# A change to a kernel

A Trainium2 kernel in Tile for eight cores. Each change is traced through the code before it is run; then its result is given, and at the end why.

## The inputs

From the reference program:

~~~python
D_MODEL = 1024
BATCH = 1
SEQ = 512
DEPTH = 2
DEC_BATCH = 1
DEC_SEQ = 512
PAST_LEN = 128
GRID_W = 64
QBLK = 128
N_MEM = 256
EPS = 1e-6
ROPE_THETA = 10000.0
A_HEADS = 8
A_KV_HEADS = 2
A_GROUP = A_HEADS // A_KV_HEADS
A_DIM = 64
B_HEADS = 4
B_DIM = 64
B_VDIM = 2 * B_DIM
A_Q = A_HEADS * A_DIM
A_KV = A_KV_HEADS * A_DIM
B_QK = B_HEADS * 2 * B_DIM
B_V = B_HEADS * B_VDIM
EVEN_IN = A_Q + 2 * A_KV + 2 * B_QK + B_V
EVEN_MIX = A_HEADS * A_DIM + B_HEADS * B_VDIM
C_HEADS = 16
C_Q_RANK = 384
C_KV_RANK = 256
C_NOPE = 64
C_ROPE = 32
C_VDIM = 64
ODD_IN = C_Q_RANK + C_KV_RANK + C_ROPE
C_MIX = C_HEADS * C_VDIM
X_HEADS = 4
X_DIM = D_MODEL // X_HEADS
D_FF = ((-(-8 * D_MODEL // 3) + 255) // 256) * 256
N_EVEN = (DEPTH + 1) // 2
N_ODD = DEPTH // 2
kernel_name = 'hybrid_gqa_diff_mla_encoder'
~~~

The reference program's inputs, by name, type and shape, before any split over the cores:

~~~text
x_prompt: bfloat16 [1, 512, 1024]
x_sample: bfloat16 [1, 512, 1024]
mem_prompt: bfloat16 [1, 256, 1024]
mem_sample: bfloat16 [1, 256, 1024]
norm_mix: bfloat16 [2, 1024]
e_w_in: bfloat16 [1, 1024, 2304]
e_q_norm: bfloat16 [1, 64]
e_k_norm: bfloat16 [1, 64]
e_lam_q1: bfloat16 [1, 64]
e_lam_k1: bfloat16 [1, 64]
e_lam_q2: bfloat16 [1, 64]
e_lam_k2: bfloat16 [1, 64]
e_subln: bfloat16 [1, 128]
e_w_out: bfloat16 [1, 1024, 1024]
o_w_in: bfloat16 [1, 1024, 672]
o_q_norm: bfloat16 [1, 384]
o_kv_norm: bfloat16 [1, 256]
o_w_uq: bfloat16 [1, 384, 1536]
o_w_ukv: bfloat16 [1, 256, 2048]
o_w_out: bfloat16 [1, 1024, 1024]
norm_cross: bfloat16 [2, 1024]
norm_mem: bfloat16 [2, 1024]
w_cq: bfloat16 [2, 1024, 1024]
w_ckv: bfloat16 [2, 1024, 2048]
w_co: bfloat16 [2, 1024, 1024]
norm_ffn: bfloat16 [2, 1024]
w_gu: bfloat16 [2, 1024, 5632]
w_down: bfloat16 [2, 2816, 1024]
final_norm: bfloat16 [1024]
~~~

## The kernel

This version passes the check below. Parts that the changes do not touch are left out, as marked.

~~~python
import contextlib
import functools
import math
import numpy as np
from concourse import mybir, bass
from concourse.masks import make_identity
from concourse.libnrt import (
    TRN2_NUM_CORES_PER_NODE as NODE,
    PhysicalAddress,
    get_dma_mask_from_physical,
    logical_to_physical_core_id,
)
BF = mybir.dt.bfloat16
F16 = mybir.dt.float16
F32 = mybir.dt.float32
AL = mybir.AluOpType
AF = mybir.ActivationFunctionType
AX = mybir.AxisListType
EPS = 1e-6
def input_shard_spec():
    return {
        "o_w_uq": (None, None, ("core_b", "hbm")),
        "o_w_ukv": (None, None, ("core_b", "hbm")),
        "w_down": (None, "hbm", None),
    }
@functools.cache
def plan(group, node_id_4, include_self):
# ... lines 28 to 31 left out
    for lg, ps in enumerate(phys_of):
# ... lines 33 to 44 left out
    return tuple(progs[p] for p in range(NODE))
def exchange(tc, group, src_of, dst_of, out, include_self=True):
    exchange_pieces(tc, group, [(src_of, dst_of, out)], include_self)
def exchange_pieces(tc, group, pieces, include_self=True):
    same = plan(group, 0, include_self) == plan(group, 1, include_self)
    nw = group if include_self else group - 1
    per = 16 // nw
    with tc.collective(
        replica_groups=[list(range(8))], shared_outs=[o for _, _, o in pieces], sems=len(pieces),
        alternate_barrier_sems=True
    ) as cc:
        for arm in tc.SwitchCoreId([mybir.EngineType.Pool], n=NODE if same else 4 * NODE):
            rank, writes = plan(group, arm.node_id_4 & 1, include_self)[arm.pa.phys]
            for r, (src_of, dst_of, out) in zip(cc.sems, pieces):
                tr = []
                for q, pd, m in writes:
                    pa = PhysicalAddress.from_phys(pd)
                    tr.append(
                        bass.RemoteDMATransfer(
                            dma_engine_mask=m,
                            srcs=[src_of(q)],
                            dsts=[bass.Dst(dst_of(rank), rid=pa.rid, pnc=pa.pnc, write_sem=r.sem)],
                        )
                    )
                cc.remote_dma_fused(tr)
        for r, (src_of, dst_of, out) in zip(cc.sems, pieces):
            cc.wait_inc(r, per * nw, acquire=[out])
# ... lines 72 to 95 left out
def rope_tables():
    S, GW = 512, 64
    f = (np.float32(10000.0) ** (-np.arange(16, dtype=np.float32) / np.float32(16))).astype(np.float32)
    r = np.repeat(np.arange(S // GW, dtype=np.float32), GW)
    c = np.tile(np.arange(GW, dtype=np.float32), S // GW)
    ax = np.concatenate([r[:, None] * f, c[:, None] * f], axis=-1).astype(np.float32)
    lin = (np.arange(S, dtype=np.float32)[:, None] * f).astype(np.float32)
    return ax, lin
class InOrder:
    def __init__(self, tc, eng):
        self.tc, self.eng = tc, eng
    def __getattr__(self, name):
        f = getattr(self.eng, name)
        def call(*a, **k):
            return self.tc.keep_in_program_order(f(*a, **k))
        return call
def kernel(tc, ins, outs):
    nc = tc.nc
    V, A, P, T, SY = nc.vector, nc.scalar, nc.gpsimd, InOrder(tc, nc.tensor), nc.sync
    V2, A2 = InOrder(tc, nc.vector), InOrder(tc, nc.scalar)
# ... lines 116 to 119 left out
    sc_mla = np.float32(96.0 ** -0.5)
# ... lines 121 to 123 left out
    cT4 = nc.inline_tensor((np.tile(cT, (4, 1)) * sc_mla).astype(np.float32), name="cos_t4")
    sT4 = nc.inline_tensor((np.tile(sT, (4, 1)) * sc_mla).astype(np.float32), name="sin_t4")
# ... lines 126 to 137 left out
    ):
        stage = contextlib.ExitStack()
        ep = stage.enter_context(tc.sbuf_pool(name="e", bufs=1))
        def zt(shape, dt, name):
            return e0.tile(shape, dt, name=name)
        def pt(shape, dt, name):
            return cp.tile(shape, dt, name=name)
        def ct(shape, dt, name):
            return ep.tile(shape, dt, name=name)
        def rt(shape, dt, name, bufs=2, tag=None):
            return rp.tile(shape, dt, name=name, tag=tag or name, bufs=bufs)
        def et(shape, dt, name, bufs=2):
            return ep.tile(shape, dt, name=name, tag=name, bufs=bufs)
        def w8():
            return wp.tile([128, 4096], BF, name="w8", tag="w8")
        def mm_t(name="mm"):
            return pp.tile([128, 512], F32, name=name, tag="mm", bufs=4)
        def tp_t(shape, dt, tag="tp"):
            return pp.tile(shape, dt, name=tag, tag=tag, bufs=2)
# ... lines 157 to 162 left out
        A.dma_start(out=gv0[:], in_=ins["norm_mix"][:, :].rearrange("l (a b) -> (l a) b", b=128))
        for r0, n in ((0, "norm_mem"), (16, "norm_cross"), (32, "norm_ffn")):
            A.dma_start(out=gv[r0:r0 + 16, :], in_=ins[n][:, :].rearrange("l (a b) -> (l a) b", b=128))
        def x_load(n):
            v = ins[n][0].rearrange("(t p) d -> p t d", p=128)
            for c in range(4):
                SY.dma_start(out=xs[:, :, c * 256:(c + 1) * 256], in_=v[:, :, c * 256:(c + 1) * 256])
# ... lines 170 to 183 left out
        mhalf = pt([128, 4], F32, "mhalf")
# ... lines 185 to 196 left out
        def load_in(cols):
            for dst, n, off in cols:
                w_, d0 = (wa, dst) if dst < 384 else (wb, dst - 384)
                SY.dma_start(out=w_[:, :, d0:d0 + n], in_=ew[:, :, bass.ds(off, n)])
# ... lines 201 to 203 left out
        def wload(src, n_a, n_c):
            t = w8()
            v = t[:, 0:n_a * n_c].rearrange("p (a c) -> p a c", a=n_a)
            if guard[0]:
                pin(P.memset(t[:, 0:1], 0.0))
                guard[0] = False
            st = 2 if n_a == 8 else 1
            for a in range(0, n_a, st):
                SY.dma_start(out=v[:, a:a + st], in_=src[:, a:a + st])
            return v
# ... lines 214 to 222 left out
        def load_ckv(l):
            src = ins["w_ckv"][l].rearrange("(a p) c -> p a c", p=128)
            v = ct([128, 8, 512], BF, f"wckv{l}")
            SY.dma_start(out=v[:, :, 0:256], in_=src[:, :, bass.ds(j * 256, 256)])
            SY.dma_start(out=v[:, :, 256:512], in_=src[:, :, bass.ds(1024 + j * 256, 256)])
            return v
# ... lines 229 to 233 left out
        def load_sq(ap):
            v = ap.rearrange("(a p) c -> p a c", p=128)
            return [wload(v[:, 0:4, :], 4, 1024), wload(v[:, 4:8, :], 4, 1024)]
        def load_ffn(l):
            gu = ins["w_gu"][l].rearrange("(a p) c -> p a c", p=128)
            par = pid % 2
            gus = []
            for c0, n in ((0, 512), (512, 512), (1024, 384)):
                g = wload(gu[:, :, bass.ds(par * 1408 + c0, n)], 8, n)
                u = wload(gu[:, :, bass.ds(2816 + par * 1408 + c0, n)], 8, n)
                gus.append((g, u))
            dn = ins["w_down"][l].rearrange("(a p) c -> p a c", p=128)
            dns = [wload(dn[:, a:a + n, :], n, 1024) for a, n in ((0, 4), (4, 4), (8, 3))]
            return gus, dns
        def bcast(ap, n, name):
            t = ct([128, n], BF, name)
            SY.dma_start(out=t[:], in_=ap.to_broadcast([128, n]))
            return t
        def rstd_of(mean, w, name):
            r = rt([128, w], F32, name)
            t = rt([128, w], F32, name + "_t")
            V.tensor_scalar(t[:], mean, EPS, None, AL.add)
            P.tensor_tensor(out=r[:], in0=t[:], in1=mhalf[:, 0:w], op=AL.pow)
            return r
        gT = pt([128, 64], F32, "gT")
        def gain_T(src, c0, n):
            gps = tp_t([128, n], BF)
            T.transpose(gps[:], src[:], idb[0:n, 0:n])
            V.tensor_copy(gT[:, c0:c0 + n], gps[:])
# ... lines 263 to 265 left out
        arena = zt([128, 5200], F16, "arena")
        qdh, qdl, kdh, kdl = (arena[:, i * 512:(i + 1) * 512] for i in range(4))
        dps = [mm_t(), mm_t()]
        def diff_mm(i, d):
            for k, src in enumerate((xh, xl)):
                T.matmul(dps[i][:], wb[:, d, i * 128:(i + 1) * 128], src[:, d, :],
                         start=(d == 0 and k == 0), stop=(d == 7 and k == 1))
# ... lines 273 to 304 left out
        def diags(r, n, name):
            ds_ = []
            for t in range(n):
                d_ = ct([128, 128], F32, f"{name}{t}")
                V.tensor_scalar(d_[:], idf[:], r[:, t:t + 1], None, AL.mult)
                ds_.append(d_)
            return ds_
# ... lines 312 to 319 left out
        def bc_rows(ds_, name):
            n = len(ds_)
            o = (ct if name == "rxb" else pt)([128, n * 128], F32, name)
            ps = mm_t()
            for t in range(n):
                T.matmul(ps[:, t * 128:(t + 1) * 128], ones[:], ds_[t][:], start=True, stop=True)
            V.tensor_copy(o[:], ps[:, 0:n * 128])
            return o
# ... lines 328 to 332 left out
        V.tensor_tensor(out=nlam[:], in0=le[:, 1:2], in1=le[:, 0:1], op=AL.subtract)
# ... lines 334 to 347 left out
        def mem_T(d):
            ps = tp_t([128, 256], BF, "pv" if d % 2 else "tp")
            for t in range(2):
                T.transpose(ps[:, t * 128:(t + 1) * 128], mem[:, t, d * 128:(d + 1) * 128], idb[:])
            A.activation(mh0[:, d, :], ps[:], AF.Copy, scale=gT[:, 16 + d:17 + d])
            V.scalar_tensor_tensor(ml0[:, d, :], ps[:], gT[:, 16 + d:17 + d], mh0[:, d, :], AL.mult, AL.subtract)
            A.activation(mh1[:, d, :], ps[:], AF.Copy, scale=gT[:, 24 + d:25 + d])
        def mem_stats():
            ssm = ct([128, 2], F32, "ssm")
            A.activation(sq[:], mem[:, 0, :], AF.Square, scale=1.0 / 32.0, accum_out=ssm[:, 0:1])
            V.tensor_tensor_reduce(sq2[:], mem[:, 1, :], mem[:, 1, :], 1.0 / 1024.0, 0.0, AL.mult, AL.add, ssm[:, 1:2])
            rm = rstd_of(ssm[:], 2, "rm")
            rmd = diags(rm, 2, "rmd")
            return rm, rmd
        def diff_out():
            rxb = bc_rows(rxd, "rxb")
            for ps, hi, lo, s in ((dps[0], qdh, qdl, 0.125), (dps[1], kdh, kdl, 1.0)):
                f = et([128, 512], F32, "dqk", 1)
                V.scalar_tensor_tensor(f[:], ps[:], s, rxb[:], AL.mult, AL.mult)
                A.copy(hi[:], f[:])
                V.tensor_tensor(out=lo[:], in0=f[:], in1=hi[:], op=AL.subtract)
        for t in range(4):
# ... lines 370 to 401 left out
            ro = et([128, 3, 64], F32, "ro")
            rv = ro[:].rearrange("p h (i two) -> p h i two", two=2)
            V.tensor_tensor(out=rv[:, :, :, 0], in0=u[0][:], in1=u[1][:], op=AL.subtract)
            P.tensor_tensor(out=rv[:, :, :, 1], in0=u[2][:], in1=u[3][:], op=AL.add)
            z = qk16[:, t]
            A.copy(z[:, 0:3, 0:64], ro[:])
            V.tensor_tensor(out=z[:, 0:2, 64:128], in0=ro[:, 0:2, :], in1=z[:, 0:2, 0:64], op=AL.subtract)
            V.tensor_copy(z[:, 2, 64:128], z[:, 2, 0:64])
            V.tensor_tensor(out=z[:, 3, 0:64], in0=ro[:, 2, :], in1=z[:, 2, 0:64], op=AL.subtract)
        def gqa_T():
            for i, dst in enumerate((qgT[0], qgT[1], kg1)):
                ps = tp_t([128, 512], F16)
                for t in range(4):
                    T.transpose(ps[:, t * 128:(t + 1) * 128], qk16[:, t, i, :], id16[:])
                V.tensor_copy(dst[:], ps[:])
            ps = tp_t([128, 512], F16)
            for t in range(4):
                T.transpose(ps[0:64, t * 128:(t + 1) * 128], qk16[:, t, 3, 0:64], id16[:])
            V.tensor_copy(kg2[0:64, :], ps[0:64, :])
        rmb = bc_rows(rmd, "rmb")
        def cross_kv(l, srcs, w, kv):
            for b in range(2):
                ps = mm_t()
                for d in range(8):
                    for k, src in enumerate(srcs):
                        T.matmul(ps[:, 0:256], w[:, d, b * 128:(b + 1) * 128], src[:, d, :],
                                 start=(d == 0 and k == 0), stop=(d == 7 and k == len(srcs) - 1))
                if l == 0:
                    f = et([128, 256], F32, "kvf")
                    V.scalar_tensor_tensor(f[:], ps[:, 0:256], 0.0625, rmb[:], AL.mult, AL.mult)
                    A.copy(kv[:, 0, b, :], f[:])
                    V.tensor_tensor(out=kv[:, 1, b, :], in0=f[:], in1=kv[:, 0, b, :], op=AL.subtract)
                else:
                    V.scalar_tensor_tensor(kv[:, 0, b, :], ps[:, 0:256], 0.0625, rmb[:], AL.mult, AL.mult)
            for t in range(2):
                ps = mm_t()
                for d in range(8):
                    for k, src in enumerate(srcs):
                        T.matmul(ps[:, 0:256], src[:, d, t * 128:(t + 1) * 128], w[:, d, 256:512],
                                 start=(d == 0 and k == 0), stop=(d == 7 and k == len(srcs) - 1))
                A.activation(kv[:, 2 - l, t, :], ps[:, 0:256], AF.Copy, scale=rm[:, t:t + 1])
        kv0 = rt([128, 3, 2, 256], F16, "kv0", 3, tag="x")
        cross_kv(0, (mh0, ml0), wckv[0], kv0)
        kva0 = pt([128, 4, 3, 2, 256], F16, "kva0")
        kva1 = pt([128, 4, 2, 2, 256], F16, "kva1")
        exchange(tc, 4, lambda q: kv0[:], lambda r: kva0[:, r], kva0[:])
        stage.close()
        wp = stack.enter_context(tc.sbuf_pool(name="w", bufs=10, reuse_waits="tile"))
        stage = contextlib.ExitStack()
        ep = stage.enter_context(tc.sbuf_pool(name="e2", bufs=1, reuse_waits="tile"))
        guard[0] = True
        w_eo = load_sq(ins["e_w_out"][0])
        w_cq = [load_sq(ins["w_cq"][0])]
        wckv1 = load_ckv(1)
        w_co = [load_sq(ins["w_co"][0])]
        def a0_max(qt, u, S):
            nm = et([128, 1], F32, "nm", 6)
            V2.tensor_reduce(nm[:], S[:], axis=AX.X, op=AL.max, negate=True)
            return nm
        def a0_exp(qt, u, S, nm):
            p = et([128, 512], F16 if u < 2 else F32, "p16" if u < 2 else "p32", 4 if u < 2 else 3)
            if u < 2:
                A2.activation(p[:], S[:], AF.Exp, bias=nm[:])
                return p, None
            sm = et([128, 1], F32, "sm", 4)
            A2.activation(p[:], S[:], AF.Exp, bias=nm[:], accum_out=sm[:])
            return p, sm
        def transpose_p(p, nb, dt, ident):
            ps = tp_t([128, nb * 128], dt)
            for k in range(nb):
                T.transpose(ps[:, k * 128:(k + 1) * 128], p[:, k * 128:(k + 1) * 128], ident[:])
            return ps
        ot = ct([128, 4, 2, 2, 128], F16, "ot")
        acc = {}
        def a0_scores(qt, u):
            qs = slice(qt * 128, (qt + 1) * 128)
            if (qt, u) == (0, 0):
                gqa_T()
            S = mm_t()
            if u < 2:
                T.matmul(S[:], qgT[u][:, qs], kg1[:], start=True, stop=False)
                T.matmul(S[:], qgT[u][0:64, qs], kg2[0:64, :], start=False, stop=True)
                return S
            cs_ = slice((u - 2) * 64, (u - 1) * 64)
            T.matmul(S[:], sid_s[:], dist_s[:, 384 - qt * 128:896 - qt * 128], start=True, stop=False)
            T.matmul(S[:], qdh[cs_, qs], kdh[cs_, :], start=False, stop=False)
            T.matmul(S[:], qdh[cs_, qs], kdl[cs_, :], start=False, stop=False)
            T.matmul(S[:], qdl[cs_, qs], kdh[cs_, :], start=False, stop=True)
            return S
        def a0_turn(qt, u, p, sm):
            if u < 2:
                tps = transpose_p(p, 4, F16, id16)
                pT = et([128, 512], F16, "pT", 3)
                (A2.copy if u == 0 else V2.tensor_copy)(pT[:], tps[:])
                return (pT,)
            tps = transpose_p(p, 4, F32, idf)
            ph = et([128, 512], F16, "ph", 3)
            pl = et([128, 512], F16, "pl", 3)
            A2.copy(ph[:], tps[:])
            V2.tensor_tensor(out=pl[:], in0=tps[:], in1=ph[:], op=AL.subtract)
            return ph, pl, sm
        def a0_values(qt, u, *pt_):
            if u < 2:
                if u == 0:
                    acc[qt]["og"] = tp_t([128, 2, 65], F32, "pv")
                og, of = acc[qt]["og"], acc[qt]["of"]
                for k in range(4):
                    for i, vv in enumerate((vgh, vgl)):
                        T.matmul(og[:, u, :], pt_[0][:, k * 128:(k + 1) * 128], vv[:, k, :],
                                 start=(k == 0 and i == 0), stop=(k == 3 and i == 1))
                if u == 1:
                    rg = et([128, 2, 1], F32, "rg")
                    V2.reciprocal(rg[:], og[:, :, 64:65])
                    V2.tensor_tensor(out=of[:, 0:128].rearrange("p (a b) -> p a b", a=2), in0=og[:, :, 0:64],
                                     in1=rg[:].to_broadcast([128, 2, 64]), op=AL.mult)
                    st = acc.pop(qt)
                    oh = et([128, 2, 256], F16, "oh")
                    def fin0():
                        V2.scalar_tensor_tensor(of[:, 128:256], st["od"][:], st["ro"][:], gsub8[:], AL.mult, AL.mult)
                        A2.copy(oh[:, 0, :], of[:])
                    def fin1():
                        V2.tensor_tensor(out=oh[:, 1, :], in0=of[:], in1=oh[:, 0, :], op=AL.subtract)
                    def fin2():
                        tps = tp_t([128, 2, 2, 128], F16)
                        for b in range(2):
                            for k in range(2):
                                T.transpose(tps[:, b, k, :], oh[:, k, b * 128:(b + 1) * 128], id16[:])
                        A2.copy(ot[:, qt], tps[:])
                    return [(0, fin0), (1, fin1), (2, fin2)]
                return []
            ph, pl, sm = pt_
            r = et([128, 1], F32, "rs", 4)
            V2.reciprocal(r[:], sm[:])
            if u == 2:
                acc[qt] = {"of": et([128, 256], F32, "of"), "od_": tp_t([128, 2, 128], F32, "pv"), "r0": r}
            od_ = acc[qt]["od_"]
            o = od_[:, u - 2, :]
            for k in range(4):
                ks = slice(k * 128, (k + 1) * 128)
                T.matmul(o, ph[:, ks], vdh[:, k, :], start=(k == 0), stop=False)
                T.matmul(o, ph[:, ks], vdl[:, k, :], start=False, stop=False)
                T.matmul(o, pl[:, ks], vdh[:, k, :], start=False, stop=(k == 3))
            if u == 3:
                od = et([128, 128], F32, "od")
                nr = et([128, 1], F32, "nr")
                V2.tensor_tensor(out=nr[:], in0=r[:], in1=nlam[:], op=AL.mult)
                V2.tensor_scalar(od[:], od_[:, 0, :], acc[qt]["r0"][:], None, AL.mult)
                V2.scalar_tensor_tensor(od[:], od_[:, 1, :], nr[:], od[:], AL.mult, AL.add)
                od2 = et([128, 128], F32, "od2")
                so = et([128, 1], F32, "so")
                V2.tensor_tensor_reduce(od2[:], od[:], od[:], 1.0 / 128.0, 0.0, AL.mult, AL.add, so[:])
                acc[qt]["od"], acc[qt]["ro"] = od, rstd_of(so[:], 1, "ro_")
            return []
        def pipeline(order, scores, smax, sexp, turn, values, ahead):
            units = [(qt, u) for qt in range(4) for u in order]
            n = len(units)
            S = [scores(*units[i]) for i in range(ahead)]
            nm, probs, turned, later = {}, {}, [], []
            def mx(i):
                nm[i] = smax(*units[i], S[i])
            def ex(i):
                probs[i] = sexp(*units[i], S[i], nm[i])
            for i in range(ahead - 1):
                mx(i)
                ex(i)
            for i in range(n + 1):
                k = i + ahead - 1
                if k < n:
                    mx(k)
                if i < n:
                    turned.append(turn(*units[i], *probs[i]))
                if k < n:
                    ex(k)
                if k + 1 < n:
                    S.append(scores(*units[k + 1]))
                for _, f in [x_ for x_ in later if x_[0] <= i]:
                    f()
                later = [x_ for x_ in later if x_[0] > i]
                if i > 0:
                    later += [(i + d_, f) for d_, f in values(*units[i - 1], *turned[i - 1])]
                    for _, f in [x_ for x_ in later if x_[0] <= i]:
                        f()
                    later = [x_ for x_ in later if x_[0] > i]
            for _, f in later:
                f()
        pipeline((2, 3, 0, 1), a0_scores, a0_max, a0_exp, a0_turn, a0_values, 3)
        ora = pt([128, 4, 2, 2, 128], F16, "ora")
        exchange(tc, 4, lambda q: ot[:, q], lambda r: ora[:, r], ora[:])
        kv1 = rt([128, 2, 2, 256], F16, "kv1", 3, tag="x")
        cross_kv(1, (mh1,), wckv1, kv1)
        exchange(tc, 4, lambda q: kv1[:], lambda r: kva1[:, r], kva1[:])
        stage.close()
        ep = stack.enter_context(tc.sbuf_pool(name="late", bufs=1, reuse_waits="tile"))
        def wrow(w, i):
            return w[i // 4][:, i % 4, :]
        PIECES = ((0, 512), (512, 256), (768, 256))
        def proj_part(pss, terms, lo_, hi_):
            for (c0, n), ps in zip(PIECES, pss):
                for i in range(lo_, hi_):
                    T.matmul(ps[:, 0:n], terms[i][0], terms[i][1][:, c0:c0 + n], start=(i == 0),
                             stop=(i == len(terms) - 1))
        def residual_T(xin, terms, goff, hl=False, scale=None, pss=None, begun=0):
            x = rt([128, 1024], F32, "x", 3)
            ss_ = rt([128, 3], F32, "ssx")
            hT = rt([128, 1280], F16, "hT") if goff is not None else None
            hv = hT[:, 0:1024].rearrange("p (a b) -> p a b", a=8) if goff is not None else None
            lo = rt([128, 8, 128], F16, "hTl", 4, tag="big2") if hl else None
            back = []
            for pi, (c0, n) in enumerate(PIECES):
                ps = mm_t() if pss is None else pss[pi]
                for i in range(begun, len(terms)):
                    l_, w = terms[i]
                    T.matmul(ps[:, 0:n], l_, w[:, c0:c0 + n], start=(i == 0), stop=(i == len(terms) - 1))
                for f in back:
                    f()
                back = []
                xp = x[:, c0:c0 + n]
                if scale is None:
                    V.tensor_tensor(out=xp, in0=xin[:, c0:c0 + n], in1=ps[:, 0:n], op=AL.add)
                else:
                    V.scalar_tensor_tensor(xp, ps[:, 0:n], scale[:], xin[:, c0:c0 + n], AL.mult, AL.add)
                def turn_x(c0=c0, n=n):
                    nb, d0 = n // 128, c0 // 128
                    tp = tp_t([128, nb, 128], F32)
                    for d in range(nb):
                        T.transpose(tp[:, d, :], x[:, c0 + d * 128:c0 + (d + 1) * 128], idf[:])
                    if hl:
                        for d in range(nb):
                            g = gT[:, goff + d0 + d:goff + d0 + d + 1]
                            A.activation(hv[:, d0 + d, :], tp[:, d, :], AF.Copy, scale=g)
                            V.scalar_tensor_tensor(lo[:, d0 + d, :], tp[:, d, :], g, hv[:, d0 + d, :],
                                                   AL.mult, AL.subtract)
                    else:
                        g = gT[:, goff + d0:goff + d0 + nb].unsqueeze(2).to_broadcast([128, nb, 128])
                        V.tensor_tensor(out=hv[:, d0:d0 + nb, :], in0=tp[:], in1=g, op=AL.mult)
                if goff is not None:
                    back.append(turn_x)
                scr = rt([128, 512], F32, "scr", 2)
                A.activation(scr[:, 0:n], xp, AF.Square, scale=1.0 / 32.0, accum_out=ss_[:, pi:pi + 1])
            for f in back:
                f()
            st = rt([128, 1], F32, "ssum")
            V.tensor_reduce(st[:], ss_[:], axis=AX.X, op=AL.add)
            r = rstd_of(st[:], 1, "rx1")
            return x, [hT, hv, lo, st], r
        DR = ((0, 6), (6, 8))
        def cross(l, x, hs, rx_):
            hl = l == 0
            srcs = [hs[1], hs[2]] if hl else [hs[1]]
            qh = rt([128, 8, 128], F16, "cqh", 4, tag="big2")
            ql = rt([128, 8, 128], F16, "cql", 4, tag="big2") if hl else None
            oT = rt([128, 8, 128], F16, "oT", 4, tag="big2")
            kva, ki, li, vi = (kva0, 0, 1, 2) if l == 0 else (kva1, 0, None, 1)
            def q_mm(h, ps, drs):
                for a_, b_ in drs:
                    for k, src in enumerate(srcs):
                        for cb in range(2):
                            c0 = h * 256 + cb * 128
                            for d in range(a_, b_):
                                T.matmul(ps[:, cb * 128:(cb + 1) * 128], wrow(w_cq[l], d)[:, c0:c0 + 128],
                                         src[:, d, :], start=(d == 0 and k == 0 and cb == 0),
                                         stop=(d == 7 and k == len(srcs) - 1 and cb == 1))
            def q_out(h, ps):
                v = ps[:, 0:256].rearrange("p (a b) -> p a b", a=2)
                A.copy(qh[:, h * 2:h * 2 + 2, :], v)
                if hl:
                    V.tensor_tensor(out=ql[:, h * 2:h * 2 + 2, :], in0=v, in1=qh[:, h * 2:h * 2 + 2, :],
                                    op=AL.subtract)
            def scores(h):
                S = mm_t()
                prs = [(qh, ki), (qh, li), (ql, ki)] if hl else [(qh, ki)]
                seq = [(a_, kva[:, h, b_, cb, :], cb) for a_, b_ in prs for cb in range(2)]
                for i, (a_, kk, cb) in enumerate(seq):
                    T.matmul(S[:, 0:256], a_[:, h * 2 + cb, :], kk, start=(i == 0), stop=(i == len(seq) - 1))
                mx = rt([128, 1], F32, "cmx", 4)
                V.tensor_reduce(mx[:], S[:, 0:256], axis=AX.X, op=AL.max)
                nm = rt([128, 1], F32, "cnm", 4)
                V.tensor_scalar(nm[:], mx[:], rx_[:], -1.0, AL.mult, AL.mult)
                p = rt([128, 256], F32, "cp", 3)
                sm = rt([128, 1], F32, "csm", 4)
                A.activation(p[:], S[:, 0:256], AF.Exp, bias=nm[:], scale=rx_[:], accum_out=sm[:])
                r = rt([128, 1], F32, "crs", 4)
                V.reciprocal(r[:], sm[:])
                pn = rt([128, 256], F16, "cpn", 4)
                V.tensor_scalar(pn[:], p[:], r[:], None, AL.mult)
                return pn
            def turn(pn):
                tps = transpose_p(pn, 2, F16, id16)
                pT = rt([128, 256], F16, "cpT", 3)
                V.tensor_copy(pT[:], tps[:])
                return pT
            def values(h, pT):
                o = tp_t([128, 2, 128], F32, "pv")
                for b in range(2):
                    for m in range(2):
                        T.matmul(o[:, b, :], kva[:, h, vi, m, b * 128:(b + 1) * 128],
                                 pT[:, m * 128:(m + 1) * 128], start=(m == 0), stop=(m == 1))
                A.copy(oT[:, h * 2:h * 2 + 2, :], o[:])
            qp = [mm_t(), mm_t()]
            q_mm(0, qp[0], DR[:1])
            q_mm(1, qp[1], DR[:1])
# ... lines 703 to 706 left out
            def q_all(h):
                ps = mm_t()
                q_mm(h, ps, ((0, 8),))
                q_out(h, ps)
            pns[0] = scores(0)
            q_all(2)
            pns[1] = scores(1)
            q_all(3)
            pns[2] = scores(2)
            pTs[0] = turn(pns[0])
            pns[3] = scores(3)
            pTs[1] = turn(pns[1])
            values(0, pTs[0])
            values(1, pTs[1])
            terms = [(oT[:, d, :], wrow(w_co[l], d)) for d in range(8)]
            pss = [mm_t() for _ in range(3)]
            proj_part(pss, terms, 0, 4)
            pTs[2] = turn(pns[2])
            pTs[3] = turn(pns[3])
            values(2, pTs[2])
            values(3, pTs[3])
            return residual_T(x, terms, 48 + 8 * l, pss=pss, begun=4)
        def ffn(l, x, hs, rx_, goff):
            hT = hs[0]
            diag = rt([128, 128], F32, "diag", 1)
            V.tensor_scalar(diag[:], idf[:], rx_[:], None, AL.mult)
            hp = arena[:, 3088:4368]
            def swap():
                rps = tp_t([128, 128], F32)
                T.matmul(rps[:], ones[:], diag[:], start=True, stop=True)
                A.copy(hT[:, 1024:1280].bitcast(F32), rps[:])
                hT32, hp32 = hT[:].bitcast(F32), hp.bitcast(F32)
                exchange(tc, 2, lambda q: hT32, lambda r: hp32, hp32, include_self=False)
            gus, dns = w_ffn[l]
            act = arena[:, 0:2816].rearrange("p (s h t) -> p s h t", s=2, h=11)
            hv = [t[:, 0:1024].rearrange("p (a b) -> p a b", a=8) for t in (hT, hp)]
            row = [t[:, 1024:1280].bitcast(F32).unsqueeze(1) for t in (hT, hp)]
            def gu(slot, h0, n, drs):
                ps = pp.tile([128, 2, 2, 128], F32, name="gu", tag="mm", bufs=4)
# ... lines 746 to 758 left out
                V.tensor_tensor(out=gs[:, 0:n], in0=ps[:, 0, 0:n, :], in1=rb, op=AL.mult)
                A.activation(th[:, 0:n], gs[:, 0:n], AF.Tanh, scale=0.5)
                V.scalar_tensor_tensor(th[:, 0:n], th[:, 0:n], 1.0, gs[:, 0:n], AL.add, AL.mult)
                V.scalar_tensor_tensor(act[:, slot, h0:h0 + n, :], th[:, 0:n], 0.5, ps[:, 1, 0:n, :], AL.mult, AL.mult)
            gu(0, 0, 2, DR)
# ... lines 764 to 768 left out
            for n in range(2):
# ... lines 770 to 772 left out
                for hb in range(11):
                    T.matmul(ps[:], act[:, 1, hb, :], wrow(dns, hb)[:, n * 512:(n + 1) * 512],
                             start=(hb == 0), stop=(hb == 10))
                (A.copy if n == 0 else V.tensor_copy)(part[n][:], ps[:])
            exchange_pieces(tc, 2, [(functools.partial(lambda n, q: part[n][:], n),
                                     functools.partial(lambda n, r: recv[n][:], n), recv[n][:]) for n in range(2)],
                            include_self=False)
            for n in range(2):
                sl = slice(n * 512, (n + 1) * 512)
                V.scalar_tensor_tensor(xr[:, sl], recv[n][:], rx_[:], x[:, sl], AL.mult, AL.add)
            return residual_T(xr, [(act[:, 0, hb, :], wrow(dns, hb)) for hb in range(11)], goff, scale=rx_)
        terms = [(ora[:, s, b, k, :], wrow(w_eo, b * 4 + s)) for s in range(4) for b in range(2) for k in range(2)]
        st_ = residual_T(xo, terms, 32, hl=True)
        w_ffn = [load_ffn(0)]
        st_ = cross(0, *st_)
        ow = ins["o_w_in"][0].rearrange("(a p) c -> p a c", p=128)
        w_oi = [wload(ow[:, 0:4, :], 4, 672), wload(ow[:, 4:8, :], 4, 672)]
        wuq = ct([128, 3, 384], BF, "wuq")
        SY.dma_start(out=wuq[:], in_=ins["o_w_uq"][0].rearrange("(a p) c -> p a c", p=128))
        wukv = ct([128, 2, 512], BF, "wukv")
        SY.dma_start(out=wukv[:], in_=ins["o_w_ukv"][0].rearrange("(a p) c -> p a c", p=128))
        cosT = ct([128, 512], F32, "cosT")
        sinT = ct([128, 512], F32, "sinT")
        SY.dma_start(out=cosT[:], in_=cT4[:, :])
        SY.dma_start(out=sinT[:], in_=sT4[:, :])
        csl = ct([128, 32], F32, "csl")
        SY.dma_start(out=csl[:], in_=csL[bass.ds(j * 128, 128), :])
        g_oq = bcast(ins["o_q_norm"][0:1, :], 384, "goq")
        g_okv = bcast(ins["o_kv_norm"][0:1, :], 256, "gokv")
        g_fin = bcast(ins["final_norm"][:].unsqueeze(0), 1024, "gfin")
        w_oo = load_sq(ins["o_w_out"][0])
        w_cq.append(load_sq(ins["w_cq"][1]))
        x, hs, rx_ = ffn(0, *st_, 8)
        hT = hs[1]
        c1 = mm_t()
        c2 = mm_t()
        for ps, o_, n in ((c2, 384, 288), (c1, 0, 384)):
            for d in range(8):
                T.matmul(ps[:, 0:n], hT[:, d, :], wrow(w_oi, d)[:, o_:o_ + n], start=(d == 0), stop=(d == 7))
        em = rt([128, 1], F32, "em")
        V.tensor_scalar(em[:], hs[3][:], EPS, EPS, AL.add, AL.mult)
        def c_var(ps, n, out):
            st = rt([128, 1], F32, "cst")
            scr = rt([128, 512], F32, "scr", 2)
            A.activation(scr[:, 0:n], ps[:, 0:n], AF.Square, scale=float(1.0 / math.sqrt(n)), accum_out=st[:])
            V.tensor_tensor(out=out, in0=st[:], in1=em[:], op=AL.add)
        cKo = ct([128, 384], F16, "cKo")
        cQo = ct([128, 386], F16, "cQo")
        c16 = ct([128, 768], F16, "c16")
        tkv = rt([128, 1], F32, "tkv")
        c_var(c2, 256, tkv[:])
        rkv2 = rt([128, 1], F32, "rkv2")
        P.tensor_tensor(out=rkv2[:], in0=tkv[:], in1=mhalf[:, 0:1], op=AL.pow)
        V.tensor_tensor(out=c16[:, 0:384], in0=c1[:, 0:384], in1=g_oq[:], op=AL.mult)
        krf = ct([128, 32], F32, "krf")
        A.activation(krf[:], c2[:, 256:288], AF.Copy, scale=rx_[:])
        kx = krf[:].rearrange("p (i two) -> p i two", two=2)
        kt = [ct([128, 16], F32, f"kt{i}") for i in range(4)]
        for i, (xx, tr) in enumerate(((0, 0), (1, 1), (0, 1), (1, 0))):
            P.tensor_tensor(out=kt[i][:], in0=kx[:, :, xx], in1=csl[:, tr * 16:tr * 16 + 16], op=AL.mult)
        kro = ct([128, 32], F32, "kro")
        ko = kro[:].rearrange("p (i two) -> p i two", two=2)
        P.tensor_tensor(out=ko[:, :, 0], in0=kt[0][:], in1=kt[1][:], op=AL.subtract)
        P.tensor_tensor(out=ko[:, :, 1], in0=kt[2][:], in1=kt[3][:], op=AL.add)
        V.scalar_tensor_tensor(c16[:, 384:640], c2[:, 0:256], rkv2[:], g_okv[:], AL.mult, AL.mult)
        V.tensor_copy(c16[:, 640:768].rearrange("p (r c) -> p r c", r=4),
                      kro[:].unsqueeze(1).to_broadcast([128, 4, 32]))
        c_var(c1, 384, cQo[:, 384:386].bitcast(F32))
        for b0, dst in ((3, cKo), (0, cQo)):
            tps = tp_t([128, 3, 128], F16)
            for b in range(3):
                T.transpose(tps[:, b, :], c16[:, (b0 + b) * 128:(b0 + b + 1) * 128], id16[:])
            A.copy(dst[:, 0:384], tps[:].rearrange("p a b -> p (a b)"))
        cKr = arena[:, 0:1536].rearrange("p (r c) -> p r c", r=4)
        cQr = arena[:, 1536:1536 + 4 * 386].rearrange("p (r c) -> p r c", r=4)
        cKo32, cQo32, cKr32, cQr32 = (v.bitcast(F32) for v in (cKo[:], cQo[:], cKr, cQr))
        exchange_pieces(tc, 4, [(lambda q: cKo32, lambda r: cKr32[:, r], cKr32),
                                (lambda q: cQo32, lambda r: cQr32[:, r], cQr32)])
        guard[0] = True
        w_co.append(load_sq(ins["w_co"][1]))
        w_ffn.append(load_ffn(1))
        cK = cKr.rearrange("p t (a b) -> p t a b", a=3)
        cQ = cQr[:, :, 0:384].rearrange("p t (a b) -> p t a b", a=3)
        wsw = ct([128, 3, 4, 16, 2], BF, "wsw")
        wu5 = wuq[:].rearrange("p a (h c) -> p a h c", c=96)
        for b in range(3):
            wr = wu5[:, b, :, 64:96].rearrange("p h (i two) -> p h i two", two=2)
            P.tensor_copy(wsw[:, b, :, :, 0], wr[:, :, :, 1])
            P.tensor_copy(wsw[:, b, :, :, 1], wr[:, :, :, 0])
        wrp = ct([128, 3, 4, 32], BF, "wrp")
        P.tensor_copy(wrp[:], wu5[:, :, :, 64:96])
        wqn = ct([128, 3, 4, 64], BF, "wqn")
        P.tensor_copy(wqn[:], wu5[:, :, :, 0:64])
        wkn = ct([128, 2, 4, 64], BF, "wkn")
        P.tensor_copy(wkn[:], wukv[:].rearrange("p a (h c) -> p a h c", c=128)[:, :, :, 0:64])
        qh_ = [ct([128, 512], F16, f"mq{i}") for i in range(4)]
        kh_ = [ct([128, 512], F16, f"mk{i}") for i in range(4)]
        for i in range(4):
            (V.tensor_copy if i < 2 else P.tensor_copy)(
                kh_[i][64:96, :].rearrange("p (a b) -> p a b", a=4), cK[64:96, :, 2, :])
        for pr_ in range(2):
            ps = mm_t()
            for b in range(2):
                T.matmul(ps[:], wkn[:, b, pr_ * 2:pr_ * 2 + 2].rearrange("p h c -> p (h c)"),
                         cK[:, :, b, :], start=(b == 0), stop=(b == 1))
            V.tensor_copy(kh_[pr_ * 2][0:64, :], ps[0:64, :])
            A.copy(kh_[pr_ * 2 + 1][0:64, :], ps[64:128, :])
        vm = ct([128, 4, 4, 65], F16, "vm")
        P.memset(vm[:, :, :, 64:65], 1.0)
        for t in range(4):
            ps = mm_t()
            for b in range(2):
                T.matmul(ps[:, 0:256], cK[:, t, b, :],
                         wukv[:, b, :].rearrange("p (h c) -> p h c", c=128)[:, :, 64:128], start=(b == 0), stop=(b == 1))
            (A.copy if t % 2 else V.tensor_copy)(vm[:, t, :, 0:64], ps[:, 0:256].rearrange("p (h c) -> p h c", c=64))
        rqa = ct([128, 4, 1], F32, "rqa")
        P.tensor_tensor(out=rqa[:], in0=cQr[:, :, 384:386].bitcast(F32), in1=mhalf[:].unsqueeze(2), op=AL.pow)
        pr1, pr2 = mm_t(), mm_t()
        for b in range(3):
            T.matmul(pr1[:], wrp[:, b].rearrange("p h c -> p (h c)"), cQ[:, :, b, :], start=(b == 0), stop=(b == 2))
        for b in range(3):
            T.matmul(pr2[:], wsw[:, b].rearrange("p h i two -> p (h i two)"), cQ[:, :, b, :],
                     start=(b == 0), stop=(b == 2))
        r1 = rt([128, 512], F32, "r1", 2, tag="scr")
        r2 = rt([128, 512], F32, "r2", 2, tag="scr")
        V.tensor_tensor(out=r1[:], in0=pr1[:], in1=cosT[:], op=AL.mult)
        V.tensor_tensor(out=r2[:], in0=pr2[:], in1=sinT[:], op=AL.mult)
        for i in range(4):
            rs_ = slice(32 * i, 32 * i + 32)
            (V if i < 2 else P).tensor_tensor(out=qh_[i][64:96, :], in0=r1[rs_, :], in1=r2[rs_, :], op=AL.add)
        for pr_ in range(2):
            ps = mm_t()
            for b in range(3):
                T.matmul(ps[:], wqn[:, b, pr_ * 2:pr_ * 2 + 2].rearrange("p h c -> p (h c)"), cQ[:, :, b, :],
                         start=(b == 0), stop=(b == 2))
            for k in range(2):
                A.activation(qh_[pr_ * 2 + k][0:64, :], ps[64 * k:64 * k + 64, :], AF.Copy, scale=float(sc_mla))
        otm = ct([128, 4, 2, 128], F16, "otm")
        accm = {}
        def mla_scores(qt, i):
            qs = slice(qt * 128, (qt + 1) * 128)
            S = mm_t()
            T.matmul(S[:], qh_[i][0:96, qs], kh_[i][0:96, :], start=True, stop=True)
            return S
        def mla_max(qt, i, S):
            mx = rt([128, 1], F32, "mmx", 6)
            V2.tensor_reduce(mx[:], S[:], axis=AX.X, op=AL.max)
            nm = rt([128, 1], F32, "mnm", 6)
            V2.tensor_scalar(nm[:], mx[:], rqa[:, qt, :], -1.0, AL.mult, AL.mult)
            return nm
        def mla_exp(qt, i, S, nm):
            p = et([128, 512], F16, "p16", 4)
            A2.activation(p[:], S[:], AF.Exp, bias=nm[:], scale=rqa[:, qt, :])
            return (p,)
        def mla_turn(qt, i, p):
            tps = transpose_p(p, 4, F16, id16)
            pT = rt([128, 512], F16, "pT", 3)
            if i % 2 == 1:
                A2.copy(pT[:], tps[:])
            else:
                V2.tensor_copy(pT[:], tps[:])
            return (pT,)
        def mla_values(qt, i, pT):
            if i == 0:
                accm[qt] = (et([128, 256], F16, "om"), tp_t([128, 4, 65], F32, "pv"))
            om, o = accm[qt]
            for k in range(4):
                T.matmul(o[:, i, :], pT[:, k * 128:(k + 1) * 128], vm[:, k, i, :], start=(k == 0), stop=(k == 3))
            if i == 3:
                ro4 = rt([128, 4, 1], F32, "ro4")
                V2.reciprocal(ro4[:], o[:, :, 64:65])
                V2.tensor_tensor(out=om[:].rearrange("p (h c) -> p h c", c=64), in0=o[:, :, 0:64],
                                 in1=ro4[:].to_broadcast([128, 4, 64]), op=AL.mult)
                def fin():
                    tps = tp_t([128, 2, 128], F16)
                    for b in range(2):
                        T.transpose(tps[:, b, :], om[:, b * 128:(b + 1) * 128], id16[:])
                    A2.copy(otm[:, qt], tps[:])
                return [(1, fin)]
            return []
        pipeline((0, 1, 2, 3), mla_scores, mla_max, mla_exp, mla_turn, mla_values, 3)
        orm = ct([128, 4, 2, 128], F16, "orm")
        exchange(tc, 4, lambda q: otm[:, q], lambda r: orm[:, r], orm[:])
        st_ = residual_T(x, [(orm[:, s, b, :], wrow(w_oo, s * 2 + b)) for s in range(4) for b in range(2)], 40)
        st_ = cross(1, *st_)
        x, _, r = ffn(1, *st_, None)
        y = ct([128, 2, 512], BF, "y")
        xg = rt([128, 1024], F32, "xg", 3, tag="x")
        for c0, n in ((0, 512), (512, 256), (768, 256)):
            V.tensor_tensor(out=xg[:, c0:c0 + n], in0=x[:, c0:c0 + n], in1=g_fin[:, c0:c0 + n], op=AL.mult)
        V.tensor_scalar(y[:, 0, :], xg[:, 0:512], r[:], None, AL.mult)
        A.activation(y[:, 1, :], xg[:, 512:1024], AF.Copy, scale=r[:])
        yas = [w8()[:].rearrange("p (a c) -> p a c", a=8) for _ in range(2)]
        gather0(tc, [(y[:, n, :], functools.partial(lambda ya, q: ya[:, q, :], yas[n]), yas[n]) for n in range(2)])
        with tc.If(pid == 0):
            for n in range(2):
                for b in range(2):
                    SY.dma_start(
                        out=outs[b][0].rearrange("(j p) d -> p j d", p=128)[:, :, n * 512:(n + 1) * 512],
                        in_=yas[n][:, b * 4:b * 4 + 4, :],
                    )
~~~

## The check

Each version is built for the chip and then run in the instruction-level simulator with its race detector on. The run must end, and the outputs must be finite and agree with the reference within bounds. A version can fail by a data race, a semaphore race, a deadlock, NaN or inf, wrong values, a read of memory that it has not written, or a refusal by the build. The simulator fills memory that was never written with NaN and refuses most reads of bytes that still belong to an earlier tile. Tile gives a tile its slot at its first write; tiles of one tag take their slots in the order in which the code first writes them, while other ready work may be reordered; a deadlock over slots is found when the kernel is built.

## Change 1, to the kernel above

~~~diff
--- before.py
+++ after.py
@@ -552,7 +552,7 @@
                 V2.tensor_tensor_reduce(od2[:], od[:], od[:], 1.0 / 128.0, 0.0, AL.mult, AL.add, so[:])
                 acc[qt]["od"], acc[qt]["ro"] = od, rstd_of(so[:], 1, "ro_")
             return []
-        def pipeline(order, scores, smax, sexp, turn, values, ahead):
+        def pipeline(order, scores, smax, sexp, turn, values, ahead, fill=None):
             units = [(qt, u) for qt in range(4) for u in order]
             n = len(units)
             S = [scores(*units[i]) for i in range(ahead)]
@@ -564,6 +564,8 @@
             for i in range(ahead - 1):
                 mx(i)
                 ex(i)
+            if fill:
+                fill()
             for i in range(n + 1):
                 k = i + ahead - 1
                 if k < n:
@@ -806,7 +808,7 @@
         hT = hs[1]
         c1 = mm_t()
         c2 = mm_t()
-        for ps, o_, n in ((c2, 384, 288), (c1, 0, 384)):
+        for ps, o_, n in ((c1, 0, 384), (c2, 384, 288)):
             for d in range(8):
                 T.matmul(ps[:, 0:n], hT[:, d, :], wrow(w_oi, d)[:, o_:o_ + n], start=(d == 0), stop=(d == 7))
         em = rt([128, 1], F32, "em")
@@ -817,13 +819,17 @@
             A.activation(scr[:, 0:n], ps[:, 0:n], AF.Square, scale=float(1.0 / math.sqrt(n)), accum_out=st[:])
             V.tensor_tensor(out=out, in0=st[:], in1=em[:], op=AL.add)
         cKo = ct([128, 384], F16, "cKo")
-        cQo = ct([128, 386], F16, "cQo")
+        cQo = ct([128, 384], F16, "cQo")
         c16 = ct([128, 768], F16, "c16")
+        tq = rt([128, 1], F32, "tq")
+        c_var(c1, 384, tq[:])
+        rq2 = rt([128, 1], F32, "rq2")
+        P.tensor_tensor(out=rq2[:], in0=tq[:], in1=mhalf[:, 0:1], op=AL.pow)
         tkv = rt([128, 1], F32, "tkv")
         c_var(c2, 256, tkv[:])
         rkv2 = rt([128, 1], F32, "rkv2")
         P.tensor_tensor(out=rkv2[:], in0=tkv[:], in1=mhalf[:, 0:1], op=AL.pow)
-        V.tensor_tensor(out=c16[:, 0:384], in0=c1[:, 0:384], in1=g_oq[:], op=AL.mult)
+        V.scalar_tensor_tensor(c16[:, 0:384], c1[:, 0:384], rq2[:], g_oq[:], AL.mult, AL.mult)
         krf = ct([128, 32], F32, "krf")
         A.activation(krf[:], c2[:, 256:288], AF.Copy, scale=rx_[:])
         kx = krf[:].rearrange("p (i two) -> p i two", two=2)
@@ -837,22 +843,21 @@
         V.scalar_tensor_tensor(c16[:, 384:640], c2[:, 0:256], rkv2[:], g_okv[:], AL.mult, AL.mult)
         V.tensor_copy(c16[:, 640:768].rearrange("p (r c) -> p r c", r=4),
                       kro[:].unsqueeze(1).to_broadcast([128, 4, 32]))
-        c_var(c1, 384, cQo[:, 384:386].bitcast(F32))
-        for b0, dst in ((3, cKo), (0, cQo)):
+        for b0, dst in ((0, cQo), (3, cKo)):
             tps = tp_t([128, 3, 128], F16)
             for b in range(3):
                 T.transpose(tps[:, b, :], c16[:, (b0 + b) * 128:(b0 + b + 1) * 128], id16[:])
             A.copy(dst[:, 0:384], tps[:].rearrange("p a b -> p (a b)"))
         cKr = arena[:, 0:1536].rearrange("p (r c) -> p r c", r=4)
-        cQr = arena[:, 1536:1536 + 4 * 386].rearrange("p (r c) -> p r c", r=4)
+        cQr = arena[:, 1536:1536 + 4 * 384].rearrange("p (r c) -> p r c", r=4)
         cKo32, cQo32, cKr32, cQr32 = (v.bitcast(F32) for v in (cKo[:], cQo[:], cKr, cQr))
-        exchange_pieces(tc, 4, [(lambda q: cKo32, lambda r: cKr32[:, r], cKr32),
-                                (lambda q: cQo32, lambda r: cQr32[:, r], cQr32)])
+        exchange_pieces(tc, 4, [(lambda q: cQo32, lambda r: cQr32[:, r], cQr32),
+                                (lambda q: cKo32, lambda r: cKr32[:, r], cKr32)])
         guard[0] = True
         w_co.append(load_sq(ins["w_co"][1]))
         w_ffn.append(load_ffn(1))
         cK = cKr.rearrange("p t (a b) -> p t a b", a=3)
-        cQ = cQr[:, :, 0:384].rearrange("p t (a b) -> p t a b", a=3)
+        cQ = cQr.rearrange("p t (a b) -> p t a b", a=3)
         wsw = ct([128, 3, 4, 16, 2], BF, "wsw")
         wu5 = wuq[:].rearrange("p a (h c) -> p a h c", c=96)
         for b in range(3):
@@ -867,6 +872,27 @@
         P.tensor_copy(wkn[:], wukv[:].rearrange("p a (h c) -> p a h c", c=128)[:, :, :, 0:64])
         qh_ = [ct([128, 512], F16, f"mq{i}") for i in range(4)]
         kh_ = [ct([128, 512], F16, f"mk{i}") for i in range(4)]
+        pr1, pr2 = mm_t(), mm_t()
+        for b in range(3):
+            T.matmul(pr1[:], wrp[:, b].rearrange("p h c -> p (h c)"), cQ[:, :, b, :], start=(b == 0), stop=(b == 2))
+        for b in range(3):
+            T.matmul(pr2[:], wsw[:, b].rearrange("p h i two -> p (h i two)"), cQ[:, :, b, :],
+                     start=(b == 0), stop=(b == 2))
+        r1 = rt([128, 512], F32, "r1", 2, tag="scr")
+        r2 = rt([128, 512], F32, "r2", 2, tag="scr")
+        V.tensor_tensor(out=r1[:], in0=pr1[:], in1=cosT[:], op=AL.mult)
+        V.tensor_tensor(out=r2[:], in0=pr2[:], in1=sinT[:], op=AL.mult)
+        rr = ct([128, 512], F16, "rr")
+        V.tensor_tensor(out=rr[:], in0=r1[:], in1=r2[:], op=AL.add)
+        for i in range(4):
+            (V if i < 2 else P).tensor_copy(qh_[i][64:96, :], rr[32 * i:32 * i + 32, :])
+        for pr_ in range(2):
+            ps = mm_t()
+            for b in range(3):
+                T.matmul(ps[:], wqn[:, b, pr_ * 2:pr_ * 2 + 2].rearrange("p h c -> p (h c)"), cQ[:, :, b, :],
+                         start=(b == 0), stop=(b == 2))
+            for k in range(2):
+                A.activation(qh_[pr_ * 2 + k][0:64, :], ps[64 * k:64 * k + 64, :], AF.Copy, scale=float(sc_mla))
         for i in range(4):
             (V.tensor_copy if i < 2 else P.tensor_copy)(
                 kh_[i][64:96, :].rearrange("p (a b) -> p a b", a=4), cK[64:96, :, 2, :])
@@ -879,34 +905,13 @@
             A.copy(kh_[pr_ * 2 + 1][0:64, :], ps[64:128, :])
         vm = ct([128, 4, 4, 65], F16, "vm")
         P.memset(vm[:, :, :, 64:65], 1.0)
-        for t in range(4):
-            ps = mm_t()
-            for b in range(2):
-                T.matmul(ps[:, 0:256], cK[:, t, b, :],
-                         wukv[:, b, :].rearrange("p (h c) -> p h c", c=128)[:, :, 64:128], start=(b == 0), stop=(b == 1))
-            (A.copy if t % 2 else V.tensor_copy)(vm[:, t, :, 0:64], ps[:, 0:256].rearrange("p (h c) -> p h c", c=64))
-        rqa = ct([128, 4, 1], F32, "rqa")
-        P.tensor_tensor(out=rqa[:], in0=cQr[:, :, 384:386].bitcast(F32), in1=mhalf[:].unsqueeze(2), op=AL.pow)
-        pr1, pr2 = mm_t(), mm_t()
-        for b in range(3):
-            T.matmul(pr1[:], wrp[:, b].rearrange("p h c -> p (h c)"), cQ[:, :, b, :], start=(b == 0), stop=(b == 2))
-        for b in range(3):
-            T.matmul(pr2[:], wsw[:, b].rearrange("p h i two -> p (h i two)"), cQ[:, :, b, :],
-                     start=(b == 0), stop=(b == 2))
-        r1 = rt([128, 512], F32, "r1", 2, tag="scr")
-        r2 = rt([128, 512], F32, "r2", 2, tag="scr")
-        V.tensor_tensor(out=r1[:], in0=pr1[:], in1=cosT[:], op=AL.mult)
-        V.tensor_tensor(out=r2[:], in0=pr2[:], in1=sinT[:], op=AL.mult)
-        for i in range(4):
-            rs_ = slice(32 * i, 32 * i + 32)
-            (V if i < 2 else P).tensor_tensor(out=qh_[i][64:96, :], in0=r1[rs_, :], in1=r2[rs_, :], op=AL.add)
-        for pr_ in range(2):
-            ps = mm_t()
-            for b in range(3):
-                T.matmul(ps[:], wqn[:, b, pr_ * 2:pr_ * 2 + 2].rearrange("p h c -> p (h c)"), cQ[:, :, b, :],
-                         start=(b == 0), stop=(b == 2))
-            for k in range(2):
-                A.activation(qh_[pr_ * 2 + k][0:64, :], ps[64 * k:64 * k + 64, :], AF.Copy, scale=float(sc_mla))
+        def mla_v():
+            for t in range(4):
+                ps = mm_t()
+                for b in range(2):
+                    T.matmul(ps[:, 0:256], cK[:, t, b, :],
+                             wukv[:, b, :].rearrange("p (h c) -> p h c", c=128)[:, :, 64:128], start=(b == 0), stop=(b == 1))
+                (A.copy if t % 2 else V.tensor_copy)(vm[:, t, :, 0:64], ps[:, 0:256].rearrange("p (h c) -> p h c", c=64))
         otm = ct([128, 4, 2, 128], F16, "otm")
         accm = {}
         def mla_scores(qt, i):
@@ -916,13 +921,11 @@
             return S
         def mla_max(qt, i, S):
             mx = rt([128, 1], F32, "mmx", 6)
-            V2.tensor_reduce(mx[:], S[:], axis=AX.X, op=AL.max)
-            nm = rt([128, 1], F32, "mnm", 6)
-            V2.tensor_scalar(nm[:], mx[:], rqa[:, qt, :], -1.0, AL.mult, AL.mult)
-            return nm
+            V2.tensor_reduce(mx[:], S[:], axis=AX.X, op=AL.max, negate=True)
+            return mx
         def mla_exp(qt, i, S, nm):
             p = et([128, 512], F16, "p16", 4)
-            A2.activation(p[:], S[:], AF.Exp, bias=nm[:], scale=rqa[:, qt, :])
+            A2.activation(p[:], S[:], AF.Exp, bias=nm[:])
             return (p,)
         def mla_turn(qt, i, p):
             tps = transpose_p(p, 4, F16, id16)
@@ -950,7 +953,7 @@
                     A2.copy(otm[:, qt], tps[:])
                 return [(1, fin)]
             return []
-        pipeline((0, 1, 2, 3), mla_scores, mla_max, mla_exp, mla_turn, mla_values, 3)
+        pipeline((0, 1, 2, 3), mla_scores, mla_max, mla_exp, mla_turn, mla_values, 3, mla_v)
         orm = ct([128, 4, 2, 128], F16, "orm")
         exchange(tc, 4, lambda q: otm[:, q], lambda r: orm[:, r], orm[:])
         st_ = residual_T(x, [(orm[:, s, b, :], wrow(w_oo, s * 2 + b)) for s in range(4) for b in range(2)], 40)
~~~

### Trace

1. The diff, in order.
   - `pipeline` gains `fill=None`, called after the prologue's `mx`/`ex` pairs.
   - The `c1`/`c2` matmul groups swap order (PSUM tag `mm`).
   - `cQo` shrinks from 386 to 384 columns. New `tq` and `rq2` (each [128,1] F32) hold the query scale, and `c16[:, 0:384]` is now written with it by `scalar_tensor_tensor`.
   - `c_var` into `cQo[:, 384:386]` is dropped, and the transpose order becomes Q then K (tag `tp`).
   - `cQr` becomes `arena[:, 1536:3072]`, and the two exchange pieces swap.
   - `cQ` takes the whole of `cQr`.
   - The rotary and query projection block moves ahead of the key block, with new `rr` [128,512] F16 and copies into `qh_`.
   - The value projection becomes `mla_v`. `rqa` goes.
   - `mla_max` returns the negated maximum. `mla_exp` loses its scale. The MLA `pipeline` call passes `mla_v`.

2. `fill`. The first call, `pipeline((2, 3, 0, 1), ..., a0_values, 3)`, passes no eighth argument, so `if fill:` is false and that pipeline is unchanged. The second passes `mla_v`, defined above the call.

3. Swapped projections. Both tiles are allocated `c1` then `c2`, and the writes now follow that order. Each is one `mm` tile of 512 F32, 2 KiB, which is one bank. Each group begins at d=0 with `start` and ends at d=7 with `stop`, in its own bank, so neither start disturbs the other.

4. Query scale: does `tq` read anything too early? `em` is written by `V.tensor_scalar(em[:], hs[3][:], EPS, EPS, ...)` before `c_var` is defined or called. `c_var(c1, 384, tq[:])` gives mean(c1²)+em, and `rq2` raises it to the power -1/2 through `mhalf[:, 0:1]`, the form `rkv2` uses. Pool operands are SBUF only. In the new `scalar_tensor_tensor`, `c1` is the only PSUM tensor; `rq2` is a pointer scalar and `g_oq` lies in SBUF. The Trainium skill's PSUM page allows one PSUM tensor input, so the instruction is legal. `cst` and `scr` have two slots each and are taken twice here, and nothing holds the first use past its add.

5. Is the algebra equal? Before, `c16` held c1·g, and `rqa` multiplied both the maximum and the exponent per query row. `rqa` was (mean(c1²)+em)^-1/2 of the sender's token, carried in two trailing F16 columns. Now that factor multiplies each token row of `c16` before transposition. Projection is linear in that row, and rotation uses tables indexed by token column, so the factor commutes with both. `sc_mla` is still in `cT4`, `sT4` and in the nope `activation`. Scores therefore arrive fully scaled: exp(S − max S) equals the old exp(r·S − r·max S). `tensor_reduce(..., negate=True)` yields −max, the form `a0_max` uses, and it goes in as `bias`. The normalised rows also suit F16 range. The values agree up to rounding.

6. Exchange geometry. `cQo[:]` bitcast is 192 F32. `cQr` is 4×384 F16, so each slot `cQr32[:, r]` is 192 F32, 768 bytes, starting at byte 3072+768r. The last slot ends at arena column 3072. `cKr` covers columns 0 to 1536, disjoint. All 384 columns of `cQo` are written by `A.copy(dst[:, 0:384], ...)`, so no unwritten column is sent.
   Do swapped pieces confuse semaphores? `zip(cc.sems, pieces)` pairs them both where writes are issued and where `wait_inc` waits, and all cores run the same list. With group 4, per = 4 and each wait is for 16 with `acquire=[out]`. Both outs remain in `shared_outs`. The pairing is consistent.

7. Moved query block: are its inputs written? `wrp`, `wsw` and `wqn` are filled by Pool copies just above, `qh_` and `kh_` are allocated above, and `cosT`/`sinT` were loaded before `ffn(0)`. Mm slots: `pr1`, `pr2` and two query tiles fill four. The first key tile then waits for a release, `pr1` by the `r1` multiply, which needs only a `scr` slot. Earlier `scr` users are the finished `c_var` squares. No later TensorE instruction is needed to free any slot.

8. `rr` copies. `rr` sums two SBUF tensors that both start at partition 0, so its inputs share a quadrant. The trip i=0 reads `rr[0:32]` on VectorE into `qh_[0][64:96]`; i=3 reads `rr[96:128]` on Pool into `qh_[3][64:96]`. One dtype, 32 partitions each side, and Pool touches only SBUF. The reader depends on the VectorE writer of `rr` through Tile's tracking. Rows 0:64 come from the `activation`, so scores over `qh_[i][0:96]` have all 96 rows. `kh_` rows likewise are written by the Pool/VectorE copy and the key tiles before the first score. Growth is 1 KiB for `rr` less small tiles; the total cannot be formed from the printed lines.

9. `mla_v` in the pipeline: can the four `mm` slots lock up? At `fill`, S[0], S[1], S[2] hold three slots. `mx(0)`, `ex(0)`, `mx(1)`, `ex(1)` are already coded. The first value tile takes the fourth slot; the second and third can take those of S[0] and S[1] after `ex(0)` and `ex(1)`. The fourth may reuse the first's after its `V.tensor_copy`.
   If slots instead rotate strictly, the fourth needs S[2] released, which is `ex(2)`, coded after `fill`. `ex(2)` needs `mx(2)`. `turn(0)` has TensorE transposes behind the value matmuls, but its copy is on `V2` after `mx(2)` and is not ahead of `ex(2)` on `A2`, since i=0 is even. So `turn(0)` does not hold up `ex(2)`.
   Next is `scores(3)`, first written after the value tiles, by which time slots free again. The last trip, i=16, has no scores, so `fill` plays no part there.

10. Is `vm` written before use? `P.memset` sets column 64, and `mla_v` sets 0:64 for t=0..3, all before trip i=1 calls `values(0)`, which reads `vm[:, k, i, :]`. Tracking orders TensorE behind these writers. Is arena data still valid for the delayed `cK` reads? The next local writer is `act` in `ffn(1)`, after the attention output exchange, and its remote `hp` columns 3088:4368 lie outside `cKr`. Parts of `ffn` are left out; nothing printed overlaps earlier.

11. Leftovers. `rqa` and `mnm` have no remaining reader in the printed code, and no `384:386` read of `cQr` survives. `mmx` with six slots is held until its `ex`, at most three units at once. `p16` and the `pT` tag are unchanged.

12. Weighing. No certain fault came out of the steps. The riskiest new access is the set of value tiles inserted between live score tiles on the four-slot `mm` tag; it is closed by `ex(0)` and `ex(1)` preceding `fill()`, and by the fourth value tile reusing the first's slot. The SBUF total is the remaining uncertainty, with about 1 KiB of growth. The forecast is a pass.

Verdict before the run: it passes the check (chance of passing: 89 in 100).

### Result

The version passed the check.

## Why change 1 passed

A near version deadlocked:

~~~text
concourse.bass_interp.DeadlockException: Deadlock detected!
Tile rr_5519 (needed by I-5520, InstTensorTensor from kernel.py::886) is waiting for a slot of tag 'scr' of pool 'r' (bufs=2); all of that tag's slots are held by r1_5515, r2_5516.
Tile w8_5462 (needed by I-5463, InstDMACopy from kernel.py::212) is waiting for a slot of tag 'w8' (without tag= or offset=, a tile's tag is its name) of pool 'w' (bufs=10); all of that tag's slots are held by w8_3384, w8_3389, w8_3394, w8_3399, w8_5431, w8_5437, w8_5442, w8_5447, w8_5452, w8_5457.
If the tiles on a line above must be live at the same time, raise bufs= for their tag or give some of them another tag.
[cut]
~~~

From that version to this one:

~~~diff
--- before.py
+++ after.py
@@ -883,5 +883,5 @@
         V.tensor_tensor(out=r1[:], in0=pr1[:], in1=cosT[:], op=AL.mult)
         V.tensor_tensor(out=r2[:], in0=pr2[:], in1=sinT[:], op=AL.mult)
-        rr = rt([128, 512], F16, "rr", 2, tag="scr")
+        rr = ct([128, 512], F16, "rr")
         V.tensor_tensor(out=rr[:], in0=r1[:], in1=r2[:], op=AL.add)
         for i in range(4):
~~~

The place most easily broken is the add that writes `rr`. `r1` and `r2` take both slots of `tag="scr"` (two buffers), and their last reader is `V.tensor_tensor(out=rr[:], in0=r1[:], in1=r2[:], op=AL.add)`. Tile gives `rr` its slot at that first write, while both inputs are still live. So `rr` must not come from `scr`: `rr = ct([128, 512], F16, "rr")` gives it its own slot in pool `late`, 1,024 bytes per partition. The add can run and then release `r1` and `r2`.

The near version differs in that line alone, `rt([128, 512], F16, "rr", 2, tag="scr")`. Its message names the loop: `rr_5519`, needed by `I-5520`, waits for a `scr` slot, and all are held by `r1_5515` and `r2_5516`. Those would be freed only after `I-5520`. The `w8` line, a load short of a weight slot, is likely a consequence of the stalled work.

The rule, a result needs a slot while its inputs hold theirs, comes from the slot rule in the statement of the check and is confirmed by the message. Before the change the rotation needed no third `scr` tile while `r1` and `r2` were live: the four adds wrote straight into `qh_[i][64:96, :]`, which are `ct` tiles. Tile found the near version's deadlock while building, so no program reached a chip; this version on a chip is not run.

The trace in hindsight. The forecast was right. Its slot reasoning in step 7 covered `r1`, `r2` and the `mm` tiles, and step 8 checked the operands and size of `rr`, but no step asked which slot `rr` takes while `r1` and `r2` hold both of `scr`. The actual risk was passed by unnamed.

Step 5 is false where it says of `rqa`, the -1/2 power, "carried in two trailing F16 columns". Those columns carried the sum before the power, as F32 bits; the receiver applied `op=AL.pow` to `cQr[:, :, 384:386].bitcast(F32)`. The algebra it concluded still holds.

The pass settles the open space total of step 8. Step 10 rested partly on left-out lines of `ffn`.

To carry over. When a change adds an intermediate computed from two tiles that already fill a two-slot tag, check that the new tile's tag is a different one, because its slot is needed at the write while both inputs are still live.
